# A change to a kernel

A Trainium2 kernel in Tile for eight cores. Each change is traced through the code before it is run; then its result is given, and at the end why.

## The inputs

From the reference program:

~~~python
D_MODEL = 2048
BATCH = 1
SEQ = 256
DEPTH = 1
N_META = 16
GRID_W = 64
C_HY = 1024
HY_ORDER = 2
HY_EMB = 33
HY_HID = 64
SHORT_K = 3
C_FN = 1024
FN_GROUPS = 4
C_NA = 1024
NA_HEADS = 16
NA_HEAD_DIM = C_NA // NA_HEADS
NA_KH_MAX = 8
NA_KW = 16
NA_QB = 16
NA_KU = 32
N_BRANCH = 3
EPS = 1e-6
NEG_INF = -1e30
SPLIT_SIZES = ((HY_ORDER + 1) * C_HY, C_HY, C_FN, C_FN, 3 * C_NA, C_NA, N_BRANCH * D_MODEL)
N_IN = sum(SPLIT_SIZES)
kernel_name = 'hybrid_hyena_fnet_natten_encoder'
_drawn_inputs = setup_float32
def setup_float32(seed: int = 0) -> dict:
    key = jax.random.key(0)
    ks = jax.random.split(key, 24)
    def nrm(k, shape, std):
        return std * jax.random.normal(k, shape, jnp.float32)
    L = SEQ + N_META
    decay0 = jnp.linspace(math.log(1e-2) / 1.5, math.log(1e-2) / 0.3, C_HY, dtype=jnp.float32)
    return {
        'x': nrm(ks[0], (BATCH, SEQ, D_MODEL), 1.0),
        'meta_tokens': nrm(ks[1], (N_META, D_MODEL), 1.0),
        'norm_g': 1.0 + nrm(ks[2], (DEPTH, D_MODEL), 0.02),
        'w_in': nrm(ks[3], (DEPTH, D_MODEL, N_IN), D_MODEL ** -0.5),
        'hy_conv_w': nrm(ks[4], (DEPTH, SHORT_K, (HY_ORDER + 1) * C_HY), SHORT_K ** -0.5),
        'hy_conv_b': nrm(ks[5], (DEPTH, (HY_ORDER + 1) * C_HY), 0.02),
        'hy_flt_w1': nrm(ks[6], (DEPTH, HY_EMB, HY_HID), HY_EMB ** -0.5),
        'hy_flt_b1': nrm(ks[7], (DEPTH, HY_HID), 0.1),
        'hy_flt_w2': nrm(ks[8], (DEPTH, HY_HID, HY_HID), HY_HID ** -0.5),
        'hy_flt_b2': nrm(ks[9], (DEPTH, HY_HID), 0.1),
        'hy_flt_w3': nrm(ks[10], (DEPTH, HY_HID, HY_HID), HY_HID ** -0.5),
        'hy_flt_b3': nrm(ks[11], (DEPTH, HY_HID), 0.1),
        'hy_flt_w4': nrm(ks[12], (DEPTH, HY_HID, HY_ORDER * 2 * C_HY), 0.5 * L ** -0.5),
        'hy_flt_freq': 1.0 + nrm(ks[13], (DEPTH, HY_HID), 0.1),
        'hy_decay': jnp.broadcast_to(decay0, (DEPTH, HY_ORDER, 2, C_HY)) + nrm(ks[14], (DEPTH, HY_ORDER, 2, C_HY), 0.1),
        'hy_skip': nrm(ks[15], (DEPTH, HY_ORDER, C_HY), 0.5),
        'na_rpb': nrm(ks[16], (DEPTH, NA_HEADS, 2 * NA_KH_MAX - 1, 2 * NA_KW - 1), 0.1),
        'na_meta_bias': nrm(ks[17], (DEPTH, NA_HEADS, N_META), 0.1),
        'w_branch_a': nrm(ks[18], (DEPTH, C_HY, D_MODEL), C_HY ** -0.5),
        'w_branch_b': nrm(ks[19], (DEPTH, C_FN, D_MODEL), C_FN ** -0.5),
        'w_branch_c': nrm(ks[20], (DEPTH, C_NA, D_MODEL), C_NA ** -0.5),
        'w_out': nrm(ks[21], (DEPTH, D_MODEL, D_MODEL), D_MODEL ** -0.5),
        'final_g': 1.0 + nrm(ks[22], (D_MODEL,), 0.02),
    }
def setup_float32(seed=0):
    import zlib
    import numpy as np
    out = dict(_drawn_inputs(seed))
    spreads = {}
    factors = {'norm_g': 4.802,
     'hy_conv_b': 3.776,
     'na_rpb': 50.936,
     'na_meta_bias': 173.157,
     'final_g': 22.656}
    for name, (base, spread) in spreads.items():
        noise = np.random.default_rng([zlib.crc32(name.encode()), seed]).standard_normal(out[name].shape)
        drawn = base * np.exp(spread * noise) if base else spread * noise
        out[name] = jnp.asarray(drawn.astype(out[name].dtype))
    for name, factor in factors.items():
        out[name] = (out[name] * factor).astype(out[name].dtype)
    return out
def setup_inputs():
    return {k: jnp.asarray(v).astype(jnp.bfloat16) for k, v in setup_float32(0).items()}
~~~

## The kernel

This version passes the check below. Lines that stand in the diff are not repeated here, as marked.

~~~python
import math
import ml_dtypes
import numpy as np
from concourse import bass, mybir
BF = mybir.dt.bfloat16
F32 = mybir.dt.float32
ACT = mybir.ActivationFunctionType
ALU = mybir.AluOpType
AX = mybir.AxisListType
L = 272
NM = 16
P = 128
ALL = ("core_a", "core_b", "hbm")
def input_shard_spec():
    return {
        "hy_decay": (None, None, None, ALL),
        "hy_skip": (None, None, ALL),
        "na_rpb": (None, ALL, None, None),
        "na_meta_bias": (None, ALL, None),
        "w_branch_a": (None, None, ALL),
        "w_branch_b": (None, None, ALL),
        "w_branch_c": (None, None, ALL),
        "w_out": (None, None, ALL),
        "final_g": (ALL,),
    }
def _bf(a):
    return np.ascontiguousarray(a.astype(np.float32).astype(ml_dtypes.bfloat16))
def _constants():
    pos = np.arange(L, dtype=np.float64)
    om = np.pi * (2 * np.arange(L, dtype=np.float64) + 1) / (2 * L)
    ang = pos[:, None] * om[None, :]
    fwd = np.stack([np.cos(ang), -np.sin(ang)], axis=1)
    inv = np.stack([np.cos(ang).T / L, -np.sin(ang).T / L], axis=1)
    a2 = 2 * np.pi * pos[:, None] * pos[None, NM:] / L
    seqm = np.stack([np.cos(a2), -np.sin(a2)], axis=1)
    c = np.arange(256, dtype=np.float64)
    ac = 2 * np.pi * c[:, None] * c[None, :] / 256
    s = 0.5 / math.sqrt(L * 256)
    chm = np.stack([np.cos(ac), np.sin(ac)], axis=1) * s
    chm = np.stack([chm[:, :, 0:128], chm[:, :, 128:256]], axis=0).reshape(2, 256, 256)
    f32 = np.float32
    t = np.linspace(0.0, 1.0, L, dtype=f32)
    bands = 16
    w = (2.0 * math.pi * np.arange(L, dtype=f32) / L)[:, None]
    f = np.linspace(1e-4, bands - 1, bands, dtype=f32)[None, :]
    feats = np.concatenate([t[:, None], np.cos(f * w), -np.sin(f * w)], axis=-1).T
    negt = np.zeros((128, 3), f32)
    for k in range(3):
        n = min(128, L - k * 128)
        negt[:n, k] = -t[k * 128:k * 128 + n]
    qc = np.arange(64)
    cs = np.clip(qc - 8, 0, 48)
    kc = np.arange(64)
    ok = (kc[None, :] >= cs[:, None]) & (kc[None, :] < cs[:, None] + 16)
    mask = np.where(ok, 0.0, -1e30)
    mask = np.concatenate([mask[::-1], mask[::-1]], axis=0)
    flip = np.zeros((128, 128))
    for b in (0, 64):
        flip[b + np.arange(64), b + 63 - np.arange(64)] = 1.0
    def main(m):
        n = m.shape[2]
        return _bf(m[:256].reshape(2, 128, 2, n).transpose(1, 0, 2, 3).reshape(128, 4, n))
    three = {}
# ... lines 64 to 76 stand in the diff
        tc.sbuf_pool(name="sb", bufs=1) as sb,
        tc.sbuf_pool(name="wk", bufs=2) as wk,
        tc.psum_pool(name="pz", bufs=2) as pz,
        tc.psum_pool(name="pt", bufs=2) as pt,
        tc.psum_pool(name="pm", bufs=4) as pm,
# ... lines 82 to 318 stand in the diff
            short_conv(px2, 2, x2, 16)
            pc = pm.tile([128, 3, 128], F32, name="pc", tag="mx")
            for m in range(3):
                for i in range(6):
                    k, c = i // 2, i % 2
                    n = 16 if k == 2 else 128
                    nc.tensor.matmul(pc[:, m, :], inv[0:n, k, c, m * 128:(m + 1) * 128], R1[0:n, c, k, :], start=(i == 0), stop=(i == 5))
            z2 = T((128, 3, 128), "z2")
            nc.vector.tensor_tensor(z2[:], pc[:], x1T[:], ALU.mult)
            phg = zproj("hg", 0, 16)
            sg = gate2(phg, "sg_a")
            xg = T((128, 256), "xg")
            nc.vector.scalar_tensor_tensor(xg[:], sg[:], 0.5, x2[:, 16:L], ALU.mult, ALU.mult)
            R2 = spectrum(z2, 1)
            pq = zproj("q", 0, 16)
            qT = T((128, 256), "qT")
            nc.scalar.activation(qT[:], pq[:, 16:L], ACT.Copy, scale=0.125)
            pk_ = zproj("k")
            kT = T((128, L), "kT")
            nc.vector.tensor_copy(kT[:], pk_[:])
            pya = pm.tile([128, 256], F32, name="pya", tag="mx")
            for i in range(6):
                k, c = i // 2, i % 2
# ... lines 342 to 361 stand in the diff
            for h in range(2):
                ptp = pt.tile([128, 3, 256], BF, name="ptp", tag="tp")
# ... lines 364 to 371 stand in the diff
                    sme = wk.tile([128, 1], F32, name="sme")
                    nc.scalar.activation(pe[:], ps[:], ACT.Exp, bias=nmx[:], accum_out=sme[:])
                    rs = wk.tile([128, 1], F32, name="rs")
                    nc.vector.reciprocal(rs[:], sme[:])
# ... lines 376 to 382 stand in the diff
            for h in range(2):
                for k in range(3):
# ... lines 385 to 401 stand in the diff
                for c in range(2):
                    nc.tensor.matmul(pa[0:n, :], fT[:, c, k * 128:k * 128 + n], chm[:, c, :], start=(c == 0), stop=(c == 1))
                nc.vector.tensor_copy(A[0:n, k, :], pa[0:n, :])
            pfg = zproj("fg", 0, 16)
            sgb = gate2(pfg, "sg_b")
            pyb = pm.tile([128, 256], F32, name="pyb", tag="mx")
            for i in range(6):
                k, c = i // 2, i % 2
# ... lines 410 to 462 stand in the diff
~~~

## The check

Each version is built for the chip and then run in the instruction-level simulator with its race detector on. The run must end, and the outputs must be finite and agree with the reference within bounds. A version can fail by a data race, a semaphore race, a deadlock, NaN or inf, wrong values, a read of memory that it has not written, or a refusal by the build. The simulator fills memory that was never written with NaN and refuses most reads of bytes that still belong to an earlier tile. Tile gives a tile its slot at its first write; tiles of one tag take their slots in the order in which the code first writes them, while other ready work may be reordered; a deadlock over slots is found when the kernel is built.

## Change 1, to the kernel above

~~~diff
--- before.py
+++ after.py
@@ -64,13 +64,17 @@
     for n, m in (("fwd", fwd), ("inv", inv), ("seqm", seqm)):
         three[n] = main(m)
         three[n + "_t"] = _bf(m[256:])
-    return dict(three, chm=_bf(chm), feats=_bf(feats),
-                negt=negt, mask=_bf(mask), flip=_bf(flip), ident=_bf(np.eye(128)))
+    blk = (np.arange(128)[:, None] // 4 == np.arange(128)[None, :] // 4).astype(f32)
+    fpad = np.zeros((128, L), f32)
+    fpad[:33] = feats
+    early = np.concatenate([np.concatenate([blk, negt, np.zeros((128, 1), f32)], 1).view(ml_dtypes.bfloat16),
+                            _bf(np.eye(128)), _bf(fpad)], axis=1)
+    late = np.concatenate([_bf(mask), _bf(flip)], axis=1)
+    return dict(three, chm=_bf(chm), early=np.ascontiguousarray(early), late=np.ascontiguousarray(late))
 def kernel(tc, ins, outs):
     nc = tc.nc
     C = {k: nc.inline_tensor(v, name="cst_" + k) for k, v in _constants().items()}
     pid = nc.sync.partition_id()
-    pida = nc.scalar.partition_id()
     out = outs[0]
     win = ins["w_in"].rearrange("o (k p) n -> p (o k) n", p=128)
     with (
@@ -82,237 +86,278 @@
     ):
         def T(shape, name, dt=BF, tag=None):
             return sb.tile(list(shape), dt, name=name, tag=tag or name)
-        xt = [T((128, 2048), "x0"), T((128, 2048), "x1"), T((16, 2048), "xm")]
-        nc.sync.dma_start(out=xt[0][:], in_=ins["x"][0, 0:128, :])
-        nc.sync.dma_start(out=xt[1][:], in_=ins["x"][0, 128:256, :])
-        nc.sync.dma_start(out=xt[2][:], in_=ins["meta_tokens"][:, :])
-        ident = T((128, 128), "ident")
-        nc.scalar.dma_start(out=ident[:], in_=C["ident"][:, :])
-        sm = T((32, 128), "sm")
+        xm = T((64, 512), "xm")
+        nc.sync.dma_start(out=xm[:], in_=ins["meta_tokens"].rearrange("t (q c) -> (t q) c", q=4))
+        xs = T((128, 512), "xs")
+        nc.sync.dma_start(
+            out=xs[:], in_=ins["x"].rearrange("o (r t) (q c) -> (o r) (t q) c", t=32, q=4)[bass.ds(pid, 1), :, :]
+            .rearrange("r p c -> (r p) c"))
+        early = T((128, 664), "early")
+        nc.scalar.dma_start(out=early[:], in_=C["early"][:, :])
+        blk = early[:, 0:264].bitcast(F32)[:, 0:128]
+        negt = early[:, 0:264].bitcast(F32)[:, 128:131]
+        ident = early[:, 264:392]
+        feats = early[0:33, 392:664]
+        gB = T((128, 512), "gB")
+        nc.sync.dma_start(out=gB[:], in_=bass.AP(ins["norm_g"], 0, [[0, 32], [512, 4], [1, 512]]))
+        wz = {}
+        def loadw(key, col, n):
+            t = T((128, 16, n), "wz_" + key)
+            nc.sync.dma_start(out=t[:], in_=win[:, :, bass.ds(col, n)])
+            wz[key] = t
+        loadw("ma", pid * 256 + 10240, 256)
+        sm = T((32, 64), "sm")
         nc.vector.memset(sm[:], 0.0)
-        nc.scalar.dma_start(out=sm[0:16, :], in_=ins["norm_g"].rearrange("o (k p) -> (o k) p", p=128))
-        nc.scalar.dma_start(
-            out=sm[16:25, :],
-            in_=ins["hy_conv_w"].rearrange("o t (b c) -> (o t b) c", c=1024)[:, bass.ds(pida * 128, 128)])
-        nc.scalar.dma_start(
-            out=sm[25:28, :],
-            in_=ins["hy_conv_b"].rearrange("o (b c) -> (o b) c", c=1024)[:, bass.ds(pida * 128, 128)])
         for i, n in enumerate(("hy_flt_b1", "hy_flt_b2", "hy_flt_b3", "hy_flt_freq")):
-            nc.gpsimd.dma_start(out=sm[28 + i:29 + i, 0:64], in_=ins[n][:, :])
-        feats = T((33, L), "feats")
-        nc.scalar.dma_start(out=feats[:], in_=C["feats"][:, :])
+            nc.scalar.dma_start(out=sm[i:1 + i, :], in_=ins[n][:, :])
         w1 = T((33, 64), "w1")
         nc.scalar.dma_start(out=w1[:], in_=ins["hy_flt_w1"][0, :, :])
         w2 = T((64, 64), "w2")
         nc.scalar.dma_start(out=w2[:], in_=ins["hy_flt_w2"][0, :, :])
         w3 = T((64, 64), "w3")
         nc.scalar.dma_start(out=w3[:], in_=ins["hy_flt_w3"][0, :, :])
-        w4 = T((64, 4, 128), "w4")
-        nc.scalar.dma_start(
-            out=w4[:],
-            in_=ins["hy_flt_w4"].rearrange("o h (q c) -> (o h) q c", c=1024)[:, :, bass.ds(pida * 128, 128)])
-        dec = T((128, 512), "dec")
-        nc.gpsimd.dma_start(
-            out=dec[:], in_=ins["hy_decay"].rearrange("a o d c -> a (o d c)")[0, :].partition_broadcast(128))
-        skip = T((1, 256), "skip")
-        nc.gpsimd.dma_start(out=skip[:], in_=ins["hy_skip"].rearrange("a o c -> a (o c)"))
-        negt = T((128, 3), "negt", F32)
-        nc.gpsimd.dma_start(out=negt[:], in_=C["negt"][:, :])
-        fwd = T((128, 3, 2, 384), "fwd")
-        inv = T((128, 3, 2, 384), "inv")
-        nc.gpsimd.memset(fwd[:, :, :, 272:384], 0.0)
-        nc.gpsimd.memset(inv[:, :, :, 272:384], 0.0)
-        seqm = T((128, 3, 2, 256), "seqm")
-        chm = T((128, 2, 256), "chm")
-        def load3(dst, name, n, eng):
-            eng.dma_start(out=dst[:, 0:2, :, 0:n].rearrange("p k c j -> p (k c) j"), in_=C[name][:, :, :])
-            eng.dma_start(out=dst[0:16, 2, :, 0:n], in_=C[name + "_t"][:, :, :])
-        mask = T((128, 64), "mask")
-        flip = T((128, 128), "flip")
-        rp = T((128, 2, 6, 64), "rp")
-        mbt = T((128, 2, 16), "mbt")
-        wz = {}
-        def loadw(key, col, n):
-            t = T((128, 16, n), "wz_" + key)
-            nc.sync.dma_start(out=t[:], in_=win[:, :, bass.ds(col, n)])
-            wz[key] = t
-        load3(fwd, "fwd", 272, nc.sync)
+        xn = [T((128, 17, 8, 16), "xn%d" % i) for i in range(2)]
+        xsn = [T((128, 2, 8, 16), "xsn%d" % i) for i in range(2)]
         ys = {b: T((128, 256), "ys_" + b) for b in "abc"}
         yg = {b: T((128, 8, 256), "yg_" + b) for b in "abc"}
-        ms = [T((128, 256), "ms%d" % i) for i in range(2)]
-        mg = [T((128, 8, 256), "mg%d" % i) for i in range(2)]
+        ms = [T((128, 256), "ms0"), T((128, 128), "ms1"), T((128, 128), "ms2")]
+        mg = [T((128, 8, 256), "mg0"), T((128, 8, 128), "mg1"), T((128, 8, 128), "mg2")]
         hs = [T((128, 130), "hs%d" % i, F32) for i in range(2)]
         hg = [T((128, 8, 130), "hg%d" % i, F32) for i in range(2)]
-        psm = pt.tile([128, 32], BF, name="psm", tag="tp")
-        nc.tensor.transpose(psm[:], sm[:], ident[0:32, 0:32])
-        smT = T((128, 32), "smT", F32)
-        nc.vector.tensor_copy(smT[:], psm[:])
-        fq = T((64, 1), "fq", F32)
-        nc.vector.tensor_scalar(fq[:], smT[0:64, 31:32], 1.0 / (2.0 * math.pi), None, ALU.mult)
-        mhalf = T((128, 3), "mhalf", F32)
+        mhalf = T((128, 2), "mhalf", F32)
         nc.vector.memset(mhalf[:], -0.5)
-        ssq = T((128, 3), "ssq", F32)
+        ssq = T((128, 2), "ssq", F32)
         nc.vector.memset(ssq[:], 1.0)
-        junk = T((128, 2048), "junk", tag="wz_ng")
-        junk2 = T((128, 2048), "junk2", tag="wz_fg")
-        nc.scalar.activation(junk[:], xt[0][:], ACT.Square, accum_out=ssq[:, 0:1])
-        nc.vector.scalar_tensor_tensor(junk2[:], xt[1][:], 1.0, xt[1][:], ALU.mult, ALU.mult, accum_out=ssq[:, 1:2])
-        nc.scalar.activation(junk[0:16, :], xt[2][:], ACT.Square, accum_out=ssq[0:16, 2:3])
-        ms_ = T((128, 3), "msq", F32)
-        nc.vector.tensor_scalar(ms_[:], ssq[:], 1.0 / 2048.0, 1e-6, ALU.mult, ALU.add)
-        rstd = T((128, 3), "rstd", F32)
-        nc.gpsimd.tensor_tensor(rstd[:], ms_[:], mhalf[:], ALU.pow)
-        for i in range(3):
-            n = 16 if i == 2 else 128
-            nc.vector.tensor_scalar(xt[i][:], xt[i][:], rstd[0:n, i:i + 1], None, ALU.mult)
-        xnT = T((128, 16, L), "xnT")
-        for g in range(8):
-            p = pt.tile([128, 2, L], BF, name="ptx", tag="tp")
+        junk = T((128, 512), "junk")
+        xg = T((128, 512), "xg")
+        xmg = T((64, 512), "xmg")
+        nc.vector.scalar_tensor_tensor(junk[0:64, :], xm[:], 1.0, xm[:], ALU.mult, ALU.mult, accum_out=ssq[0:64, 1:2])
+        nc.vector.scalar_tensor_tensor(junk[:], xs[:], 1.0, xs[:], ALU.mult, ALU.mult, accum_out=ssq[:, 0:1])
+        pss = pt.tile([128, 2], F32, name="pss", tag="tp")
+        nc.tensor.matmul(pss[:], blk, ssq[:], start=True, stop=True)
+        nc.vector.tensor_tensor(xmg[:], xm[:], gB[0:64, :], ALU.mult)
+        msq = T((128, 2), "msq", F32)
+        nc.vector.tensor_scalar(msq[:], pss[:], 1.0 / 2048.0, 1e-6, ALU.mult, ALU.add)
+        rstd = T((128, 2), "rstd", F32)
+        nc.gpsimd.tensor_tensor(rstd[:], msq[:], mhalf[:], ALU.pow)
+        nc.vector.tensor_tensor(xg[:], xs[:], gB[:], ALU.mult)
+        nc.vector.tensor_scalar(xg[:], xg[:], rstd[:, 0:1], None, ALU.mult)
+        nc.vector.tensor_scalar(xmg[:], xmg[:], rstd[0:64, 1:2], None, ALU.mult)
+        for h in range(2):
+            p = pt.tile([128, 2, 128], BF, name="ptx", tag="tp")
             for j in range(2):
-                k = 2 * g + j
-                nc.tensor.transpose(p[:, j, 16:144], xt[0][:, k * 128:(k + 1) * 128], ident[:])
-                nc.tensor.transpose(p[:, j, 144:272], xt[1][:, k * 128:(k + 1) * 128], ident[:])
-                nc.tensor.transpose(p[:, j, 0:16], xt[2][:, k * 128:(k + 1) * 128], ident[0:16, 0:16])
-            if g % 2 == 0:
-                nc.vector.tensor_tensor(
-                    xnT[:, 2 * g:2 * g + 2, :], p[:],
-                    smT[:, 2 * g:2 * g + 2].unsqueeze(2).broadcast_to([128, 2, L]), ALU.mult)
-            else:
-                for j in range(2):
-                    nc.scalar.activation(xnT[:, 2 * g + j, :], p[:, j, :], ACT.Copy, scale=smT[:, 2 * g + j:2 * g + j + 1])
-        MAGIC = 12582912.0
-        hprev = feats
-        for i, w in enumerate((w1, w2, w3)):
-            ph = pm.tile([64, L], F32, name="ph", tag="mx")
-            nc.tensor.matmul(ph[:], w[:], hprev[:], start=True, stop=True)
-            u_ = wk.tile([64, L], F32, name="mlp_u")
-            nc.vector.tensor_scalar(u_[:], ph[:], smT[0:64, 28 + i:29 + i], fq[:], ALU.add, ALU.mult)
-            r_ = wk.tile([64, L], F32, name="mlp_r")
-            nc.vector.tensor_scalar(r_[:], u_[:], MAGIC, MAGIC, ALU.add, ALU.subtract)
-            nc.vector.tensor_tensor(u_[:], u_[:], r_[:], ALU.subtract)
-            h_ = wk.tile([64, L], BF, name="mlp_h")
-            nc.scalar.activation(h_[:], u_[:], ACT.Sin, scale=6.2831845)
-            hprev = h_
-        ad = T((128, 512), "ad", F32)
-        nc.vector.scalar_tensor_tensor(ad[:], dec[:], -1.0, dec[:], ALU.mult, ALU.max)
-        kk = T((128, 3, 4, 128), "kk")
-        ksum = T((128, 3, 2, 128), "ksum")
-        kdif = T((128, 3, 2, 128), "kdif")
-        for k in range(3):
-            n = 16 if k == 2 else 128
-            pk = pm.tile([128, 512], F32, name="pk", tag="mx")
-            nc.tensor.matmul(pk[0:n, :], hprev[:, k * 128:k * 128 + n], w4[:].rearrange("h q c -> h (q c)"), start=True, stop=True)
-            ex = wk.tile([128, 512], F32, name="ex")
-            nc.scalar.activation(ex[0:n, :], ad[0:n, :], ACT.Exp, scale=negt[0:n, k:k + 1])
-            nc.vector.tensor_tensor(kk[0:n, k, :, :].rearrange("p q c -> p (q c)"), pk[0:n, :], ex[0:n, :], ALU.mult)
-            if k == 0:
-                nc.vector.tensor_copy(
-                    kk[0:1, 0, :, :].rearrange("p (o d) c -> p o d c", d=2)[:, :, 1, :],
-                    skip[:].rearrange("p (o c) -> p o c", o=2))
-            kv = kk[0:n, k, :, :].rearrange("p (o d) c -> p o d c", d=2)
-            nc.gpsimd.tensor_tensor(ksum[0:n, k, :, :], kv[:, :, 0, :], kv[:, :, 1, :], ALU.add)
-            nc.gpsimd.tensor_tensor(kdif[0:n, k, :, :], kv[:, :, 1, :], kv[:, :, 0, :], ALU.subtract)
-        Kf = T((128, 2, 2, 3, 128), "Kf")
-        for m in range(3):
-            pK = pm.tile([128, 2, 256], F32, name="pK", tag="mx")
-            for c in range(2):
-                src = ksum if c == 0 else kdif
-                for k in range(3):
-                    n = 16 if k == 2 else 128
-                    nc.tensor.matmul(
-                        pK[:, c, :], fwd[0:n, k, c, m * 128:(m + 1) * 128],
-                        src[0:n, k, :, :].rearrange("p o c -> p (o c)"), start=(k == 0), stop=(k == 2))
-            nc.scalar.activation(Kf[:, 0, :, m, :], pK[:, 0, :].rearrange("p (o c) -> p o c", o=2), ACT.Copy)
-            nc.vector.tensor_copy(Kf[:, 1, :, m, :], pK[:, 1, :].rearrange("p (o c) -> p o c", o=2))
-        loadw("u", pid * 128, 128)
-        loadw("x1", pid * 128 + 1024, 128)
-        load3(inv, "inv", 272, nc.sync)
-        loadw("x2", pid * 128 + 2048, 128)
-        loadw("hg", pid * 128 + 3072, 128)
-        loadw("q", pid * 128 + 6144, 128)
-        loadw("k", pid * 128 + 7168, 128)
-        loadw("v", pid * 128 + 8192, 128)
-        nc.sync.dma_start(out=mask[:], in_=C["mask"][:, :])
-        nc.sync.dma_start(out=flip[:], in_=C["flip"][:, :])
+                nc.tensor.transpose(p[:, j, :], xg[:, (2 * h + j) * 128:(2 * h + j + 1) * 128], ident)
+            for j in range(2):
+                dst = xsn[h][:, :, 4 * j:4 * j + 4, :]
+                src = p[:, j, :].rearrange("p (s t q) -> p s q t", s=2, q=4)
+                if j == 0:
+                    nc.vector.tensor_copy(dst, src)
+                else:
+                    nc.scalar.activation(dst, src, ACT.Copy)
+        pmt = pt.tile([128, 4, 64], BF, name="pmt", tag="tp")
+        for j in range(4):
+            nc.tensor.transpose(pmt[:, j, :], xmg[:, j * 128:(j + 1) * 128], ident[0:64, 0:64])
         for h in range(2):
-            for lo in range(2):
-                nc.sync.dma_start(
-                    out=rp[64 * lo:64 * lo + 64, h, :, :],
-                    in_=bass.AP(ins["na_rpb"], h * 465 + (5 - lo) * 31 - 48, [[1, 64], [31, 6], [1, 64]]))
-        nc.sync.dma_start(
-            out=mbt[:].rearrange("p h m -> p (h m)"),
-            in_=ins["na_meta_bias"].rearrange("a h m -> a (h m)")[0, :].partition_broadcast(128))
-        loadw("ng", pid * 128 + 9216, 128)
-        loadw("fn", (pid // 2) * 256 + 4096, 256)
-        load3(seqm, "seqm", 256, nc.sync)
-        nc.sync.dma_start(out=chm[:], in_=C["chm"].rearrange("h (k p) n -> h p k n", p=128)[bass.ds(pid % 2, 1), :, :, :].rearrange("h p k n -> (h p) k n"))
-        loadw("fg", pid * 128 + 5120, 128)
-        loadw("mc", pid * 256 + 10240 + 4096, 256)
-        loadw("mb", pid * 256 + 10240 + 2048, 256)
-        loadw("ma", pid * 256 + 10240, 256)
-        def zproj(key, c0=0, lo=0):
-            p = pz.tile([128, L], F32, name="pzt", tag="z")
-            w = wz[key]
-            for k in range(16):
-                nc.tensor.matmul(p[:, lo:L], w[:, k, c0:c0 + 128], xnT[:, k, lo:L], start=(k == 0), stop=(k == 15))
-            return p
-        def short_conv(p, b, o, lo):
-            cw = lambda t: smT[:, 16 + 3 * t + b:17 + 3 * t + b]
-            acc = wk.tile([128, L], F32, name="cacc")
-            nc.scalar.activation(acc[:, lo:L], p[:, lo:L], ACT.Identity, bias=smT[:, 25 + b:26 + b], scale=cw(1))
-            a = max(lo, 1)
-            nc.vector.scalar_tensor_tensor(acc[:, a:L], p[:, a - 1:L - 1], cw(0), acc[:, a:L], ALU.mult, ALU.add)
-            nc.vector.scalar_tensor_tensor(o[:, lo:L - 1], p[:, lo + 1:L], cw(2), acc[:, lo:L - 1], ALU.mult, ALU.add)
-            nc.vector.tensor_copy(o[:, L - 1:L], acc[:, L - 1:L])
-        def gate2(p, name):
-            th = wk.tile([128, 256], F32, name="gth")
-            nc.scalar.activation(th[:], p[:, 16:L], ACT.Tanh, scale=0.5)
-            g = T((128, 256), name)
-            nc.vector.scalar_tensor_tensor(g[:], th[:], 1.0, p[:, 16:L], ALU.add, ALU.mult)
-            return g
-        upad = T((128, 384), "upad")
-        x1pad = T((128, 384), "x1pad")
-        nc.gpsimd.memset(upad[:, 272:384], 0.0)
-        nc.gpsimd.memset(x1pad[:, 272:384], 0.0)
-        def to_tok(src, name):
-            p = pt.tile([128, 3, 128], BF, name="ptt", tag="tp")
+            nc.vector.tensor_copy(
+                xn[h][:, 0, :, :].rearrange("p (j q) t -> p j q t", q=4),
+                pmt[:, 2 * h:2 * h + 2, :].rearrange("p j (t q) -> p j q t", q=4))
+        load_order = mybir.EngineType.SP, mybir.EngineType.Pool
+        groups = [list(range(8))]
+        recvs = [xn[0][:, 1:17], xn[1][:, 1:17]] + [t[:] for t in (yg["a"], yg["b"], yg["c"], *mg, *hg)]
+        with (
+            tc.manual_schedule(engines=set(load_order)),
+            tc.collective(replica_groups=groups, shared_outs=recvs, sems=10) as cc,
+        ):
+            def gather(dst, src, i):
+                inc = cc.remote_dma_broadcast_einops(dst, src, remote_sem=cc.sems[i], repeat="R p f -> S p R f")
+                cc.wait_inc(cc.sems[i], inc, acquire=[dst])
+            for h in range(2):
+                gather(xn[h][:, 1:17].rearrange("p (r s) k t -> p r (s k t)", r=8),
+                       xsn[h][:].rearrange("p s k t -> p (s k t)"), 8 + h)
+            wz["u"] = T((128, 16, 128), "wz_u")
+            nc.gpsimd.memset(wz["u"][0:1, 0, 0:1], 0.0)
+            dec = T((128, 512), "dec")
+            nc.gpsimd.dma_start(
+                out=dec[:], in_=ins["hy_decay"].rearrange("a o d c -> a (o d c)")[0, :].partition_broadcast(128))
+            skip = T((1, 256), "skip")
+            nc.gpsimd.dma_start(out=skip[:], in_=ins["hy_skip"].rearrange("a o c -> a (o c)"))
+            fwd = T((128, 3, 2, 384), "fwd")
+            inv = T((128, 3, 2, 384), "inv")
+            nc.gpsimd.memset(fwd[:, :, :, 272:384], 0.0)
+            nc.gpsimd.memset(inv[:, :, :, 272:384], 0.0)
+            upad = T((128, 384), "upad")
+            x1pad = T((128, 384), "x1pad")
+            nc.gpsimd.memset(upad[:, 272:384], 0.0)
+            nc.gpsimd.memset(x1pad[:, 272:384], 0.0)
+            def load3(dst, name, n):
+                nc.sync.dma_start(out=dst[:, 0:2, :, 0:n].rearrange("p k c j -> p (k c) j"), in_=C[name][:, :, :])
+                nc.sync.dma_start(out=dst[0:16, 2, :, 0:n], in_=C[name + "_t"][:, :, :])
+            nc.sync.dma_start(out=wz["u"][:], in_=win[:, :, bass.ds(pid * 128, 128)])
+            w4 = T((64, 4, 128), "w4")
+            nc.sync.dma_start(
+                out=w4[:],
+                in_=ins["hy_flt_w4"].rearrange("o h (q c) -> (o h) q c", c=1024)[:, :, bass.ds(pid * 128, 128)])
+            cv = T((12, 128), "cv")
+            nc.sync.dma_start(
+                out=cv[0:9, :],
+                in_=ins["hy_conv_w"].rearrange("o t (b c) -> (o t b) c", c=1024)[:, bass.ds(pid * 128, 128)])
+            nc.sync.dma_start(
+                out=cv[9:12, :],
+                in_=ins["hy_conv_b"].rearrange("o (b c) -> (o b) c", c=1024)[:, bass.ds(pid * 128, 128)])
+            loadw("mc", pid * 256 + 10240 + 4096, 256)
+            loadw("x1", pid * 128 + 1024, 128)
+            load3(fwd, "fwd", 272)
+            loadw("x2", pid * 128 + 2048, 128)
+            load3(inv, "inv", 272)
+            loadw("hg", pid * 128 + 3072, 128)
+            loadw("q", pid * 128 + 6144, 128)
+            loadw("k", pid * 128 + 7168, 128)
+            late = T((128, 192), "late")
+            nc.sync.dma_start(out=late[:], in_=C["late"][:, :])
+            mask = late[:, 0:64]
+            flip = late[:, 64:192]
+            rp = T((128, 2, 6, 64), "rp")
+            for h in range(2):
+                for lo in range(2):
+                    nc.sync.dma_start(
+                        out=rp[64 * lo:64 * lo + 64, h, :, :],
+                        in_=bass.AP(ins["na_rpb"], h * 465 + (5 - lo) * 31 - 48, [[1, 64], [31, 6], [1, 64]]))
+            mbt = T((128, 2, 16), "mbt")
+            nc.sync.dma_start(
+                out=mbt[:].rearrange("p h m -> p (h m)"),
+                in_=ins["na_meta_bias"].rearrange("a h m -> a (h m)")[0, :].partition_broadcast(128))
+            loadw("v", pid * 128 + 8192, 128)
+            loadw("ng", pid * 128 + 9216, 128)
+            loadw("fn", (pid // 2) * 256 + 4096, 256)
+            seqm = T((128, 3, 2, 256), "seqm")
+            load3(seqm, "seqm", 256)
+            chm = T((128, 2, 256), "chm")
+            nc.sync.dma_start(out=chm[:], in_=C["chm"].rearrange("h (k p) n -> h p k n", p=128)[bass.ds(pid % 2, 1), :, :, :].rearrange("h p k n -> (h p) k n"))
+            loadw("fg", pid * 128 + 5120, 128)
+            loadw("mb", pid * 256 + 10240 + 2048, 256)
+            wb = {b: T((128, 8, 256), "wb_" + b) for b in "acb"}
+            for b in "acb":
+                nc.sync.dma_start(out=wb[b][:], in_=ins["w_branch_" + b].rearrange("o (k p) n -> p (o k) n", p=128))
+            psm = pt.tile([64, 32], BF, name="psm", tag="tp")
+            nc.tensor.transpose(psm[:], sm[:], ident[0:32, 0:32])
+            fb = T((64, 32), "fb", F32)
+            nc.vector.tensor_copy(fb[:], psm[:])
+            fq = T((64, 1), "fq", F32)
+            nc.vector.tensor_scalar(fq[:], fb[:, 3:4], 1.0 / (2.0 * math.pi), None, ALU.mult)
+            MAGIC = 12582912.0
+            hprev = feats
+            for i, w in enumerate((w1, w2, w3)):
+                ph = pm.tile([64, L], F32, name="ph", tag="mx")
+                nc.tensor.matmul(ph[:], w[:], hprev, start=True, stop=True)
+                u_ = T((64, L), "mlp_u%d" % i, F32, tag="mlp_u")
+                nc.vector.tensor_scalar(u_[:], ph[:], fb[:, i:1 + i], fq[:], ALU.add, ALU.mult)
+                r_ = T((64, L), "mlp_r%d" % i, F32, tag="mlp_r")
+                nc.vector.tensor_scalar(r_[:], u_[:], MAGIC, MAGIC, ALU.add, ALU.subtract)
+                nc.vector.tensor_tensor(u_[:], u_[:], r_[:], ALU.subtract)
+                h_ = wk.tile([64, L], BF, name="mlp_h")
+                nc.scalar.activation(h_[:], u_[:], ACT.Sin, scale=6.2831845)
+                hprev = h_[:]
+            ad = T((128, 512), "ad", F32)
+            nc.vector.scalar_tensor_tensor(ad[:], dec[:], -1.0, dec[:], ALU.mult, ALU.max)
+            kk = T((128, 3, 4, 128), "kk")
+            ksum = T((128, 3, 2, 128), "ksum")
+            kdif = T((128, 3, 2, 128), "kdif")
             for k in range(3):
-                nc.tensor.transpose(p[:, k, :], src[:, k * 128:(k + 1) * 128], ident[:])
-            t = T((128, 3, 128), name)
-            nc.scalar.activation(t[:], p[:], ACT.Copy)
-            return t
-        def spectrum(v, o):
-            V = wk.tile([128, 2, 384], BF, name="Vs")
-            for c in range(2):
-                pv = pm.tile([128, 3, 128], F32, name="pv", tag="mx")
-                for m in range(3):
+                n = 16 if k == 2 else 128
+                pk = pm.tile([128, 512], F32, name="pk", tag="mx")
+                nc.tensor.matmul(pk[0:n, :], hprev[:, k * 128:k * 128 + n], w4[:].rearrange("h q c -> h (q c)"), start=True, stop=True)
+                ex = wk.tile([128, 512], F32, name="ex")
+                nc.scalar.activation(ex[0:n, :], ad[0:n, :], ACT.Exp, scale=negt[0:n, k:k + 1])
+                nc.vector.tensor_tensor(kk[0:n, k, :, :].rearrange("p q c -> p (q c)"), pk[0:n, :], ex[0:n, :], ALU.mult)
+                if k == 0:
+                    nc.vector.tensor_copy(
+                        kk[0:1, 0, :, :].rearrange("p (o d) c -> p o d c", d=2)[:, :, 1, :],
+                        skip[:].rearrange("p (o c) -> p o c", o=2))
+                kv = kk[0:n, k, :, :].rearrange("p (o d) c -> p o d c", d=2)
+                nc.gpsimd.tensor_tensor(ksum[0:n, k, :, :], kv[:, :, 0, :], kv[:, :, 1, :], ALU.add)
+                nc.gpsimd.tensor_tensor(kdif[0:n, k, :, :], kv[:, :, 1, :], kv[:, :, 0, :], ALU.subtract)
+            Kf = T((128, 2, 2, 3, 128), "Kf")
+            for m in range(3):
+                pK = pm.tile([128, 2, 256], F32, name="pK", tag="mx")
+                for c in range(2):
+                    src = ksum if c == 0 else kdif
                     for k in range(3):
                         n = 16 if k == 2 else 128
-                        nc.tensor.matmul(pv[:, m, :], fwd[0:n, k, c, m * 128:(m + 1) * 128], v[0:n, k, :], start=(k == 0), stop=(k == 2))
-                nc.scalar.activation(V[:, c, :], pv[:].rearrange("p a b -> p (a b)"), ACT.Copy)
-            t1 = wk.tile([128, 2, 384], BF, name="sp1")
-            t2 = wk.tile([128, 2, 384], BF, name="sp2")
-            kr = Kf[:, 0, o, :, :].rearrange("p a b -> p (a b)").unsqueeze(1).broadcast_to([128, 2, 384])
-            ki = Kf[:, 1, o, :, :].rearrange("p a b -> p (a b)").unsqueeze(1).broadcast_to([128, 2, 384])
-            nc.vector.tensor_tensor(t1[:], V[:], kr, ALU.mult)
-            nc.vector.tensor_tensor(t2[:], V[:], ki, ALU.mult)
-            R = wk.tile([128, 2, 3, 128], BF, name="spR")
-            Rf = R[:].rearrange("p c a b -> p c (a b)")
-            nc.vector.tensor_tensor(Rf[:, 0, :], t1[:, 0, :], t2[:, 1, :], ALU.add)
-            nc.vector.tensor_tensor(Rf[:, 1, :], t1[:, 1, :], t2[:, 0, :], ALU.subtract)
-            return R
-        groups = [list(range(8))]
-        recvs = [yg["a"], yg["b"], yg["c"], mg[0], mg[1], hg[0], hg[1]]
-        with tc.collective(replica_groups=groups, shared_outs=[t[:] for t in recvs], sems=7) as cc:
-            def gather(dst, src, i):
-                inc = cc.remote_dma_broadcast_einops(dst[:], src[:], remote_sem=cc.sems[i], repeat="R p f -> S p R f")
-                cc.wait_inc(cc.sems[i], inc, acquire=[dst[:]])
+                        nc.tensor.matmul(
+                            pK[:, c, :], fwd[0:n, k, c, m * 128:(m + 1) * 128],
+                            src[0:n, k, :, :].rearrange("p o c -> p (o c)"), start=(k == 0), stop=(k == 2))
+                nc.scalar.activation(Kf[:, 0, :, m, :], pK[:, 0, :].rearrange("p (o c) -> p o c", o=2), ACT.Copy)
+                nc.vector.tensor_copy(Kf[:, 1, :, m, :], pK[:, 1, :].rearrange("p (o c) -> p o c", o=2))
+            def zproj(key, c0=0, lo=0):
+                p = pz.tile([128, L], F32, name="pzt", tag="z")
+                w = wz[key]
+                for i in range(16):
+                    h, j, q = i // 8, (i // 4) % 2, i % 4
+                    nc.tensor.matmul(
+                        p[:, lo:L].rearrange("p (s t) -> p s t", t=16), w[:, 4 * q + 2 * h + j, c0:c0 + 128],
+                        xn[h][:, lo // 16:17, 4 * j + q, :], start=(i == 0), stop=(i == 15))
+                return p
+            def short_conv(p, b, o, lo):
+                cw = lambda t: cvT[:, 3 * t + b:1 + 3 * t + b]
+                acc = wk.tile([128, L], F32, name="cacc")
+                nc.scalar.activation(acc[:, lo:L], p[:, lo:L], ACT.Identity, bias=cvT[:, 9 + b:10 + b], scale=cw(1))
+                a = max(lo, 1)
+                nc.vector.scalar_tensor_tensor(acc[:, a:L], p[:, a - 1:L - 1], cw(0), acc[:, a:L], ALU.mult, ALU.add)
+                nc.vector.scalar_tensor_tensor(o[:, lo:L - 1], p[:, lo + 1:L], cw(2), acc[:, lo:L - 1], ALU.mult, ALU.add)
+                nc.vector.tensor_copy(o[:, L - 1:L], acc[:, L - 1:L])
+            def gate2(p, name):
+                th = wk.tile([128, 256], F32, name="gth")
+                nc.scalar.activation(th[:], p[:, 16:L], ACT.Tanh, scale=0.5)
+                g = T((128, 256), name)
+                nc.vector.scalar_tensor_tensor(g[:], th[:], 1.0, p[:, 16:L], ALU.add, ALU.mult)
+                return g
+            def to_tok(src, name):
+                p = pt.tile([128, 3, 128], BF, name="ptt", tag="tp")
+                for k in range(3):
+                    nc.tensor.transpose(p[:, k, :], src[:, k * 128:(k + 1) * 128], ident)
+                t = T((128, 3, 128), name)
+                nc.scalar.activation(t[:], p[:], ACT.Copy)
+                return t
+            def spectrum(v, o):
+                V = wk.tile([128, 2, 384], BF, name="Vs")
+                for c in range(2):
+                    pv = pm.tile([128, 3, 128], F32, name="pv", tag="mx")
+                    for m in range(3):
+                        for k in range(3):
+                            n = 16 if k == 2 else 128
+                            nc.tensor.matmul(pv[:, m, :], fwd[0:n, k, c, m * 128:(m + 1) * 128], v[0:n, k, :], start=(k == 0), stop=(k == 2))
+                    nc.scalar.activation(V[:, c, :], pv[:].rearrange("p a b -> p (a b)"), ACT.Copy)
+                t1 = wk.tile([128, 2, 384], BF, name="sp1")
+                t2 = wk.tile([128, 2, 384], BF, name="sp2")
+                kr = Kf[:, 0, o, :, :].rearrange("p a b -> p (a b)").unsqueeze(1).broadcast_to([128, 2, 384])
+                ki = Kf[:, 1, o, :, :].rearrange("p a b -> p (a b)").unsqueeze(1).broadcast_to([128, 2, 384])
+                nc.vector.tensor_tensor(t1[:], V[:], kr, ALU.mult)
+                nc.vector.tensor_tensor(t2[:], V[:], ki, ALU.mult)
+                R = wk.tile([128, 2, 3, 128], BF, name="spR")
+                Rf = R[:].rearrange("p c a b -> p c (a b)")
+                nc.vector.tensor_tensor(Rf[:, 0, :], t1[:, 0, :], t2[:, 1, :], ALU.add)
+                nc.vector.tensor_tensor(Rf[:, 1, :], t1[:, 1, :], t2[:, 0, :], ALU.subtract)
+                return R
+            tg = {}
+            def merge_gate(b, m):
+                p = zproj("m" + b, m * 128, 16)
+                t = T((128, 256), "tg_%s%d" % (b, m))
+                nc.scalar.activation(t[:], p[:, 16:L], ACT.Tanh, scale=0.5)
+                tg[b, m] = t
+            merge_gate("a", 0)
+            merge_gate("a", 1)
+            pcv = pt.tile([128, 12], BF, name="pcv", tag="tp")
+            nc.tensor.transpose(pcv[:], cv[:], ident[0:12, 0:12])
+            cvT = T((128, 12), "cvT", F32)
+            nc.vector.tensor_copy(cvT[:], pcv[:])
             pu = zproj("u")
             short_conv(pu, 0, upad, 0)
             uT = to_tok(upad, "uT")
+            merge_gate("c", 0)
             px1 = zproj("x1")
             short_conv(px1, 1, x1pad, 0)
             x1T = to_tok(x1pad, "x1T")
+            merge_gate("c", 1)
             R1 = spectrum(uT, 0)
             px2 = zproj("x2")
             x2 = T((128, L), "x2c")
@@ -342,20 +387,20 @@
                 n = 16 if k == 2 else 128
                 nc.tensor.matmul(pya[:], R2[0:n, c, k, :], inv[0:n, k, c, 16:272], start=(i == 0), stop=(i == 5))
             nc.vector.tensor_tensor(ys["a"][:], pya[:], xg[:], ALU.mult)
-            gather(yg["a"], ys["a"], 0)
+            gather(yg["a"][:], ys["a"][:], 0)
             pv_ = zproj("v")
             vT = T((128, L), "vT")
             nc.scalar.activation(vT[:], pv_[:], ACT.Copy)
             ptv = pt.tile([128, 3, 128], BF, name="ptv", tag="tp")
             for k in range(3):
                 n = 16 if k == 2 else 128
-                nc.tensor.transpose(ptv[0:n, k, :], vT[:, k * 128:k * 128 + n], ident[:])
+                nc.tensor.transpose(ptv[0:n, k, :], vT[:, k * 128:k * 128 + n], ident)
             V = T((128, 3, 128), "Vtok")
             nc.vector.tensor_copy(V[:, 0:2, :], ptv[:, 0:2, :])
             nc.vector.tensor_copy(V[0:16, 2, :], ptv[0:16, 2, :])
             nc.gpsimd.tensor_tensor(
                 rp[:].rearrange("p h j c -> p (h j) c"), rp[:].rearrange("p h j c -> p (h j) c"),
-                mask[:].unsqueeze(1).broadcast_to([128, 12, 64]), ALU.add)
+                mask.unsqueeze(1).broadcast_to([128, 12, 64]), ALU.add)
             png = zproj("ng", 0, 16)
             sgc = gate2(png, "sg_c")
             PT = T((128, 2, 3, 256), "PT")
@@ -364,8 +409,8 @@
                 for t in range(2):
                     ps = pm.tile([128, L], F32, name="ps", tag="mx")
                     nc.tensor.matmul(ps[:], qT[64 * h:64 * h + 64, t * 128:(t + 1) * 128], kT[64 * h:64 * h + 64, :], start=True, stop=False)
-                    nc.tensor.matmul(ps[:, 16:L], flip[:], rp[:, h, 2 - 2 * t:6 - 2 * t, :].rearrange("p j c -> p (j c)"), start=False, stop=False)
-                    nc.tensor.matmul(ps[:, 0:16], ident[:], mbt[:, h, :], start=False, stop=True)
+                    nc.tensor.matmul(ps[:, 16:L], flip, rp[:, h, 2 - 2 * t:6 - 2 * t, :].rearrange("p j c -> p (j c)"), start=False, stop=False)
+                    nc.tensor.matmul(ps[:, 0:16], ident, mbt[:, h, :], start=False, stop=True)
                     nmx = wk.tile([128, 1], F32, name="nmx")
                     nc.vector.tensor_reduce(nmx[:], ps[:], axis=AX.X, op=ALU.max, negate=True)
                     pe = wk.tile([128, L], BF, name="pe")
@@ -376,7 +421,7 @@
                     nc.vector.tensor_scalar(pe[:], pe[:], rs[:], None, ALU.mult)
                     for k in range(3):
                         n = 16 if k == 2 else 128
-                        nc.tensor.transpose(ptp[0:n, k, t * 128:(t + 1) * 128], pe[:, k * 128:k * 128 + n], ident[:])
+                        nc.tensor.transpose(ptp[0:n, k, t * 128:(t + 1) * 128], pe[:, k * 128:k * 128 + n], ident)
                 nc.scalar.activation(PT[:, h, 0:2, :], ptp[:, 0:2, :], ACT.Copy)
                 nc.vector.tensor_copy(PT[0:16, h, 2, :], ptp[0:16, 2, :])
             po = pm.tile([128, 256], F32, name="po", tag="mx")
@@ -385,17 +430,18 @@
                     n = 16 if k == 2 else 128
                     nc.tensor.matmul(po[64 * h:64 * h + 64, :], V[0:n, k, 64 * h:64 * h + 64], PT[0:n, h, k, :], start=(k == 0), stop=(k == 2))
             nc.vector.scalar_tensor_tensor(ys["c"][:], po[:], 0.5, sgc[:], ALU.mult, ALU.mult)
-            gather(yg["c"], ys["c"], 1)
-            wb = {}
-            for b in "cba":
-                wb[b] = T((128, 8, 256), "wb_" + b, tag={"c": "wz_u", "b": "wz_x1", "a": "wz_x2"}[b])
-            for b in "cba":
-                nc.sync.dma_start(out=wb[b][:], in_=ins["w_branch_" + b].rearrange("o (k p) n -> p (o k) n", p=128))
-            fT = T((128, 2, L), "fT")
+            gather(yg["c"][:], ys["c"][:], 1)
+            wo = T((128, 16, 256), "wo", tag="wz_ma")
+            nc.sync.dma_start(out=wo[:], in_=ins["w_out"].rearrange("o (k p) n -> p (o k) n", p=128))
+            xres = T((128, 2, 256), "xres", tag="xg")
+            nc.sync.dma_start(out=xres[:], in_=ins["x"].rearrange("o (t p) n -> p (o t) n", p=128)[:, :, bass.ds(pid * 256, 256)])
+            fg = T((128, 256), "fgain", tag="junk")
+            nc.sync.dma_start(out=fg[:], in_=ins["final_g"][:].partition_broadcast(128))
+            fT = T((128, 2, L), "fT", tag="xs")
             for c in range(2):
                 pf = zproj("fn", c * 128)
                 nc.scalar.activation(fT[:, c, :], pf[:], ACT.Copy)
-            A = T((128, 3, 256), "A")
+            A = T((128, 3, 256), "A", tag="gB")
             for k in range(3):
                 n = 16 if k == 2 else 128
                 pa = pm.tile([128, 256], F32, name="pa", tag="mx")
@@ -410,53 +456,53 @@
                 n = 16 if k == 2 else 128
                 nc.tensor.matmul(pyb[:], A[0:n, k, c * 128:(c + 1) * 128], seqm[0:n, k, c, :], start=(i == 0), stop=(i == 5))
             nc.vector.tensor_tensor(ys["b"][:], pyb[:], sgb[:], ALU.mult)
-            gather(yg["b"], ys["b"], 2)
-            wo = T((128, 16, 256), "wo", tag="wz_fn")
-            nc.sync.dma_start(out=wo[:], in_=ins["w_out"].rearrange("o (k p) n -> p (o k) n", p=128))
-            xres = T((128, 2, 256), "xres")
-            nc.sync.dma_start(out=xres[:], in_=ins["x"].rearrange("o (t p) n -> p (o t) n", p=128)[:, :, bass.ds(pid * 256, 256)])
-            fg = T((128, 256), "fgain")
-            nc.sync.dma_start(out=fg[:], in_=ins["final_g"][:].partition_broadcast(128))
-            tg = {}
-            for b in "acb":
-                for m in range(2):
-                    p = zproj("m" + b, m * 128, 16)
-                    t = T((128, 256), "tg_%s%d" % (b, m))
-                    nc.scalar.activation(t[:], p[:, 16:L], ACT.Tanh, scale=0.5)
-                    tg[b, m] = t
-            for m in range(2):
+            gather(yg["b"][:], ys["b"][:], 2)
+            merge_gate("b", 0)
+            merge_gate("b", 1)
+            def branches(m, t0, n, dst):
                 acc = None
                 for b in "acb":
-                    p = pm.tile([128, 256], F32, name="pb", tag="mx")
+                    p = pm.tile([128, n], F32, name="pb", tag="mx")
                     for r in range(8):
-                        nc.tensor.matmul(p[:], wb[b][:, r, m * 128:(m + 1) * 128], yg[b][:, r, :], start=(r == 0), stop=(r == 7))
-                    t = wk.tile([128, 256], F32, name="mt_" + b)
-                    nc.vector.scalar_tensor_tensor(t[:], tg[b, m][:], 1.0, p[:], ALU.add, ALU.mult)
+                        nc.tensor.matmul(p[:], wb[b][:, r, m * 128:(m + 1) * 128], yg[b][:, r, t0:t0 + n], start=(r == 0), stop=(r == 7))
+                    t = wk.tile([128, 256], F32, name="mt_" + b)[:, 0:n]
+                    nc.vector.scalar_tensor_tensor(t, tg[b, m][:, t0:t0 + n], 1.0, p[:], ALU.add, ALU.mult)
                     if acc is None:
                         acc = t
                     elif b == "c":
-                        nc.vector.tensor_tensor(acc[:], acc[:], t[:], ALU.add)
+                        nc.vector.tensor_tensor(acc, acc, t, ALU.add)
                     else:
-                        nc.vector.tensor_tensor(ms[m][:], acc[:], t[:], ALU.add)
-                gather(mg[m], ms[m], 3 + m)
+                        nc.vector.tensor_tensor(dst[:], acc, t, ALU.add)
+            branches(0, 0, 256, ms[0])
+            gather(mg[0][:], ms[0][:], 3)
+            branches(1, 0, 128, ms[1])
+            gather(mg[1][:], ms[1][:], 4)
+            branches(1, 128, 128, ms[2])
+            gather(mg[2][:], ms[2][:], 5)
+            po_ = [pm.tile([128, 256], F32, name="pout%d" % t, tag="mx") for t in range(2)]
             for t in range(2):
-                p = pm.tile([128, 256], F32, name="pout", tag="mx")
-                for m in range(2):
-                    for r in range(8):
-                        nc.tensor.matmul(p[:], mg[m][:, r, t * 128:(t + 1) * 128], wo[:, 2 * r + m, :], start=(m == 0 and r == 0), stop=(m == 1 and r == 7))
+                for r in range(8):
+                    nc.tensor.matmul(po_[t][:], mg[0][:, r, t * 128:(t + 1) * 128], wo[:, 2 * r, :], start=(r == 0), stop=False)
+            for t in range(2):
+                for r in range(8):
+                    nc.tensor.matmul(po_[t][:], mg[1 + t][:, r, :], wo[:, 2 * r + 1, :], start=False, stop=(r == 7))
                 hf = wk.tile([128, 256], F32, name="hf")
-                nc.vector.scalar_tensor_tensor(hf[:], p[:], 0.5, xres[:, t, :], ALU.mult, ALU.add)
+                nc.vector.scalar_tensor_tensor(hf[:], po_[t][:], 0.5, xres[:, t, :], ALU.mult, ALU.add)
                 jk = wk.tile([128, 256], BF, name="jk")
                 nc.scalar.activation(jk[:], hf[:], ACT.Square, accum_out=hs[t][:, 128:129])
                 nc.vector.tensor_tensor(hs[t][:].bitcast(BF)[:, 0:256], hf[:], fg[:], ALU.mult)
                 nc.vector.memset(hs[t][:, 129:130], 0.0)
-                gather(hg[t], hs[t], 5 + t)
+                gather(hg[t][:], hs[t][:], 6 + t)
             for t in range(2):
                 tot = wk.tile([128, 1], F32, name="tot")
                 nc.vector.tensor_reduce(tot[:], hg[t][:, :, 128], axis=AX.X, op=ALU.add)
                 nc.vector.tensor_scalar(tot[:], tot[:], 1.0 / 2048.0, 1e-6, ALU.mult, ALU.add)
                 fr = wk.tile([128, 1], F32, name="fr")
                 nc.gpsimd.tensor_tensor(fr[:], tot[:], mhalf[:, 0:1], ALU.pow)
-                o = T((128, 8, 256), "o%d" % t, tag="x%d" % t)
-                nc.vector.tensor_scalar(o[:], hg[t][:].bitcast(BF)[:, :, 0:256], fr[:], None, ALU.mult)
-                nc.sync.dma_start(out=out[0, t * 128:(t + 1) * 128, :], in_=o[:].rearrange("p r c -> p (r c)"))
+                hb = hg[t][:].bitcast(BF)
+                oa = T((128, 5, 256), "oa%d" % t, tag=("wz_u", "wz_x1")[t])
+                nc.vector.tensor_scalar(oa[:], hb[:, 0:5, 0:256], fr[:], None, ALU.mult)
+                nc.sync.dma_start(out=out[0, t * 128:(t + 1) * 128, 0:1280], in_=oa[:].rearrange("p r c -> p (r c)"))
+                ob = T((128, 3, 256), "ob%d" % t, tag=("wz_x2", "wz_hg")[t])
+                nc.scalar.activation(ob[:], hb[:, 5:8, 0:256], ACT.Copy, scale=fr[:])
+                nc.scalar.dma_start(out=out[0, t * 128:(t + 1) * 128, 1280:2048], in_=ob[:].rearrange("p r c -> p (r c)"))
~~~

### Trace

1. Diff, in order.
- Constants: `ident`, `feats`, `negt` and a new `blk` pack into `early`; `mask` and `flip` pack into `late`. `pida` goes.
- Normalisation: each core takes 32 tokens (`xs`), plus the meta tokens (`xm`), a gain tile `gB`, and a block-ones matmul into `pss` (tag `tp`).
- Gather: `xn` and `xsn` replace `xnT`, on semaphores 8 and 9; `sems=10`.
- Loads move under `tc.manual_schedule` on SP and Pool; `wz["u"]` gets a one-element memset.
- `zproj` is re-indexed; `cv`/`cvT` replace part of `smT`; `merge_gate` calls are spread out.
- Tail: `wo`, `xres`, `fgain`, `fT`, `A`, `oa`, `ob` reuse tags; `mg` splits in three; `po_` holds two `mx` banks.

2. Do the packed offsets hold? `blk` is 128 fp32, `negt` 3, zeros 1: 132 words, 264 bf16. `ident` is 264:392 and `feats` 392:664, which is 272 = L columns. The tile is 664 wide. `[:, 128:131]` of the fp32 view is `negt`. `late` is 64 + 128 = 192. Each view starts on its element size. Offsets agree.

3. Token sums. `xs` uses `(t q)` with t=32, q=4, so partition 4t+q holds quarter q of token t. `blk` is 1 where p//4 agrees, so `pss` column 0 gives each partition its token's full sum. Column 1 covers 64 partitions; rows 64 to 127 of `ssq` keep the memset 1.0, and those results are unused because `rstd[0:64, 1:2]` is read. No unwritten byte enters the matmul.

4. `gB`: `[[0, 32], [512, 4], [1, 512]]` walks 32×4×512 = 65536 elements into [128, 512]. In order, partition 4t+q gets `norm_g[512q + c]`, which matches step 3. The two sides differ in rank (3 against 2) with equal counts. Does the builder object? The Trainium skill does not say; the values are right, the element is contiguous, and a source may repeat, as the Trainium skill's "DMA: Bandwidth & Descriptors" states. A residual uncertainty, not a finding.

5. Transposed layout. Feature = 512q + 128(2h+j) + p, so w block k = 4q + 2h + j. The copy puts `p[:, j]` as `p s q t` in `xsn[h][:, :, 4j+q, :]`. `zproj`:
- i=0: h,j,q = 0,0,0, w block 0, xn[0] slot 0.
- i=6: h=0, j=1, q=2, w block 9, xn[0] slot 6; feature 2·512+128 = 1152 = 9·128.
- i=15: h=1, j=1, q=3, w block 15, xn[1] slot 7.
All agree, each block once. `start` at 0 and `stop` at 15 make one group in one bank.

6. Token order in the gather. `xn[h][:, 1:17]` as `p r (s k t)` has s stride 128, k 16, t 1, so it merges to runs of 256, equal to `xsn` 2·8·16. Core r fills s = 1+2r and 2+2r, tokens 32r to 32r+31. Slot 0 is meta, written by `nc.vector.tensor_copy` from `pmt` as `p j (t q) -> p j q t`. With lo=16, `lo // 16` = 1 skips meta. Could a peer's write collide with that copy? The shared range starts at slot 1, so the bytes are disjoint, and both tags are used once.

7. Semaphores: 8, 9 for xn; 0, 1, 2 for a, c, b; 3, 4, 5 for mg; 6, 7 for hg. Ten indices, each used once, and ten entries in `recvs`: 2+3+3+2. No wait can be met by another gather's increments.

8. Does fixed SP/Pool order form a cycle? Pool: two gathers, the memset on `wz["u"]`, `dec`, `skip`. Each core's send precedes its own wait, so even a blocking Pool wait is satisfied. SP's u load waits for that memset. Then loads into fresh tags. `wo` (tag `wz_ma`) waits for `merge_gate("a", ·)`, traced earlier and needing only `xn` and `ma`. `xres` (tag `xg`) follows the second `xg` tile, the gate read by `ys["a"]`, also earlier. Every wait points backwards in program order, so no cycle closes.

9. Tag reuse, who still reads? `fT` on `xs`: last reader is the `xg` multiply. `A` on `gB`: same. `fgain` on `junk`: no reader. `oa` on `wz_u`/`wz_x1` and `ob` on `wz_x2`/`wz_hg`: finished projections. The rebinding `xg = T((128, 256), "xg")` comes after the transposes, so the names resolve properly.

10. Small operands. `sm` rows 0 to 3 are b1, b2, b3, freq; `fb[:, i]` and `fb[:, 3:4]` agree. `cv` rows 3t+b and 9+b agree with `cvT`. Pool's pow takes SBUF only. `ident`, `mask`, `flip` are views and are used without `[:]`. Transposes write even bf16 counts (128, 64, 32, 12). All `bass.ds(pid…)` uses are on `nc.sync`.

11. Space, bytes per partition, padded to 32.
- sb: xm, xs, early, gB 1024+1088+1344+1536 = 4992; weights 4·8192 + 9·4096 = 69632; sm, w1–w3 512; xn, xsn 9728; ys, yg 13824; ms, mg 9216; hs, hg 9408; four statistics 128; junk, xg, xmg 3072; dec, skip 1536; fwd, inv 9216; pads 1536; w4, cv, late, rp, mbt 3264; seqm, chm 4096; wb 12288; fb, fq 160; mlp 2176; ad 2048; kk, ksum, kdif, Kf 9216; tg, cvT 3136; uT, x1T, z2, x2c, gates 4384; qT, kT, vT 1600; Vtok, PT 3840. Sum 179008.
- wk: mlp_h 544, ex 2048, cacc 1088, gth 1024, Vs/sp1/sp2/spR 6144, pe 544, mt 3072, hf 1024, jk 512, five small 160: 16160, doubled 32320.
Total 211328 against about 208 KiB, the usable size in the Trainium skill's "SBUF — State Buffer". It fits with about 1,500 to spare on the printed tiles.

12. PSUM: 2+2+4 banks. `po_` holds two of four `mx` banks; the branch tiles are first written earlier and released by their DVE reads. Separate banks keep the interleaved groups apart; `start=(r == 0)` occurs once per bank, and `stop` ends at the second pass. `mg[1 + t]` holds tokens of half t for m=1, paired with `wo[:, 2 * r + 1, :]`. Correct.

13. Output: `oa` covers r 0 to 4 (columns 0:1280), `ob` r 5 to 7 (1280:2048). `fr[:]` is an fp32 [128,1] scale, legal on ScalarE. The writes are disjoint.

14. Weighing: no fault was found. The riskiest new access is peers' writes into `xn[h][:, 1:17]`, closed by `cc.wait_inc(cc.sems[i], inc, acquire=[dst])` and the shared range starting at 1. Remaining doubt lies in the tight SBUF total and the ranks of the `gB` load. The forecast is a pass.

Verdict before the run: it passes the check (chance of passing: 79 in 100).

### Result

The version produced NaN or inf.

~~~text
concourse.bass_interp.WorkerFailure: Worker process crashed during simulation: 1 (exit code 1), 2 (exit code 1), 3 (exit code 1), 4 (exit code 1), 5 (exit code 1), 6 (exit code 1), 7 (exit code 1), 8 (exit code 1)
Worker 1 raised bass_rust.NonfiniteError: cst_early has 2 nan elements, 0.00235316265060241%
(The other workers' errors are in this exception's `raised`, and on stderr.)
~~~

## Trying a fix

The message names `cst_early`: 2 NaN elements, 0.002353 percent, which is 2 of 128 × 664 = 84992 bf16 elements. `early` joins `blk`, `negt` and a zero column in fp32, then applies `.view(ml_dtypes.bfloat16)`. Every fp32 word becomes two bf16 elements. The halves of 1.0 and 0.0 are finite, so `negt` is left: the low half of -t holds arbitrary mantissa bits, which can read as an all-ones exponent. The packing line set this off; the DMA merely carries the bytes. The repair tried here gives the constant a dtype in which all its words are finite. In fp32 they are, because a pair of bf16 values takes its exponent from a finite bf16 high half. The tile can keep its offsets and views. `late` holds only bf16 values, and `hs` and `hg` are already fp32.

~~~diff
--- before.py
+++ after.py
@@ -71,5 +71,5 @@
                             _bf(np.eye(128)), _bf(fpad)], axis=1)
     late = np.concatenate([_bf(mask), _bf(flip)], axis=1)
-    return dict(three, chm=_bf(chm), early=np.ascontiguousarray(early), late=np.ascontiguousarray(late))
+    return dict(three, chm=_bf(chm), early=np.ascontiguousarray(early).view(f32), late=np.ascontiguousarray(late))
 def kernel(tc, ins, outs):
     nc = tc.nc
@@ -94,5 +94,5 @@
             .rearrange("r p c -> (r p) c"))
         early = T((128, 664), "early")
-        nc.scalar.dma_start(out=early[:], in_=C["early"][:, :])
+        nc.scalar.dma_start(out=early[:].bitcast(F32), in_=C["early"][:, :])
         blk = early[:, 0:264].bitcast(F32)[:, 0:128]
         negt = early[:, 0:264].bitcast(F32)[:, 128:131]
~~~

The constant becomes [128, 332] fp32, and the destination view has 664 / 2 = 332 words per row, so the load neither casts nor moves a byte. `blk` and `negt` are read as fp32, `ident` and `feats` as bf16, each finite in its own dtype. SBUF use is unchanged. Some packed pairs are fp32 subnormals, which a plain copy should keep. The larger risk is a race or wrong values later in the change, since the first run stopped at a constant. Chance of passing: 82 in 100.

The patched version passed the check.

The run confirms that the fp32 declaration ends the failure and that the rest of the change passes. The patch only quiets the check: the same bytes land in `early` (it was not run on a chip), and every view reads them as before. It adds no order and gives up no part of the change. The two hunks were tested only together. The fp32 declaration is not the only possible repair: keeping `negt` in an F32 constant of its own, as before the change, would also keep its words out of a bf16 tensor. That was not run.

## Why change 1 failed

The deciding rule, that the source of a plain DMA copy must be finite in the dtype of the view through which it is read, comes from the simulator's source; the load reads `C["early"][:, :]` without a bitcast, so here that dtype is the declared bf16. Before the change `negt` was loaded as its own F32 constant and tile.

On a chip the plain copy moves bytes and `negt` is read back as fp32, so only the checker objects.

The trace in hindsight. Step 2 stopped short, though what it states is true. It checked `early` for word counts, offsets and alignment, and ended "Offsets agree". No step asked what the fp32 halves are as values of bf16, the dtype in which the load reads them, though the check lists NaN or inf as a failure. The printed `negt[:n, k] = -t[...]`, with t a `linspace` of 272 points, and `.view(ml_dtypes.bfloat16)` would have shown the risk: 270 fractions, each with about a 1 in 256 chance of an all-ones exponent field in its low half.

Step 14's finding of no fault and its forecast of a pass were therefore false, and it put the doubt in SBUF space and in the ranks of the `gB` load. Both stand unchanged in the patched version. The byte totals of step 11 recount to 179008 and 211328, and the `zproj` indices of step 5 also recount.

To carry over. When constants of different dtypes are packed into one tensor, check that every element a read covers is finite in the dtype of that read's view under this checker: the halves of a finite fp32 value seen as bf16 can be NaN or inf, while finite bf16 pairs seen as fp32 cannot.
